# A change to a kernel

A Trainium2 kernel in raw Bass. Each change is traced through the code before it is run; then its result is given, and at the end why.

## The inputs

From the reference program:

~~~python
D_MODEL = 2048
BATCH = 1
SEQ = 256
DEPTH = 1
CHUNK = 64
N_MIXERS = 2
N_RWKV = (DEPTH + N_MIXERS - 1) // N_MIXERS
N_MAMBA = DEPTH // N_MIXERS
RWKV_HEAD = 64
RWKV_HEADS = D_MODEL // RWKV_HEAD
LORA_DECAY = 96
LORA_ICLR = 96
LORA_VALUE = 64
LORA_GATE = 256
GN_EPS = 64e-5
SSM_INNER = 2 * D_MODEL
SSM_HEAD = 64
SSM_HEADS = SSM_INNER // SSM_HEAD
SSM_GROUPS = 8
SSM_HPG = SSM_HEADS // SSM_GROUPS
SSM_STATE = 128
SSM_CONV = 4
SSM_BC = SSM_GROUPS * SSM_STATE
SSM_CONV_DIM = SSM_INNER + 2 * SSM_BC
SSM_PROJ = SSM_INNER + SSM_CONV_DIM + SSM_HEADS
FFN_HIDDEN = 5504
FFN_CONV = 3
RMS_EPS = 1e-6
N_MOD = 6
ATTN_WIDTH = D_MODEL // 2
HEAD_DIM = 64
N_Q_HEADS = ATTN_WIDTH // HEAD_DIM
N_KV_HEADS = 2
GROUP = N_Q_HEADS // N_KV_HEADS
KV_WIDTH = N_KV_HEADS * HEAD_DIM
WINDOW = 128
BLOCK = 128
RNN_WIDTH = D_MODEL - ATTN_WIDTH
RNN_HEAD_DIM = 128
N_RNN_HEADS = RNN_WIDTH // RNN_HEAD_DIM
MIX_WIDTH = ATTN_WIDTH + RNN_WIDTH
D_FF = 4 * D_MODEL
EPS = 1e-6
def setup_inputs(seed=0):
    out = dict(first_inputs(seed))
    for name, value in second_inputs(seed + 1).items():
        if name != "x":
            out[name + "_2"] = value
    return out
def setup_inputs(seed=0):
    import zlib
    import numpy as np
    out = dict(_drawn_inputs(seed))
    spreads = {}
    factors = {'rwkv_w1': 3.418,
     'rwkv_w2': 3.391,
     'rwkv_a0': 2.79,
     'rwkv_ln_b': 8.0,
     'ffn_conv_b': 8.0,
     'rnn_lb_logits_2': 8.0,
     'rnn_norm_gain_2': 2.827,
     'attn_sinks_2': 2.728,
     'attn_out_gain_2': 3.177}
    for name, (base, spread) in spreads.items():
        noise = np.random.default_rng([zlib.crc32(name.encode()), seed]).standard_normal(out[name].shape)
        drawn = base * np.exp(spread * noise) if base else spread * noise
        out[name] = jnp.asarray(drawn.astype(out[name].dtype))
    for name, factor in factors.items():
        out[name] = (out[name] * factor).astype(out[name].dtype)
    return out
~~~

## The kernel

This version passes the check below. Parts that the changes do not touch are left out, as marked.

~~~python
from contextlib import ExitStack
import numpy as np
import concourse.bass as bass
from concourse import mybir
ALU = mybir.AluOpType
ACT = mybir.ActivationFunctionType
AX = mybir.AxisListType.X
F32 = mybir.dt.float32
FR = mybir.dt.float32r
U32 = mybir.dt.uint32
P = 128
T = 256
D = 2048
ND = D // P
# ... lines 15 to 20 left out
KAPPA = float(np.exp(-0.5))
RAWN = 4
WN = 3
# ... lines 24 to 41 left out
class Engine:
# ... lines 43 to 45 left out
    def wait(self, *tokens):
        for t in tokens:
# ... lines 48 to 53 left out
            if self.seen.get(id(sem), 0) < value:
                self.seen[id(sem)] = value
                self.queue.append(lambda e, sem=sem, value=value: e.wait_ge(sem, value))
    def op(self, fn, *tokens, sig=True, chain=None):
        self.wait(*tokens)
        if (self.chained if chain is None else chain) and self.n:
            self.wait((self.sem, self.n))
        if sig:
            self.n += 1
            self.queue.append(lambda e, sem=self.sem: fn(e).then_inc(sem, 1))
            return (self.sem, self.n)
        self.queue.append(fn)
        return None
    def last(self):
        return (self.sem, self.n) if self.n else None
class DmaSem:
    def __init__(self, sem):
        self.sem, self.n = sem, 0
    def start(self, queue, out, in_, *tokens):
        queue.wait(*tokens)
        self.n += 16
        queue.queue.append(lambda e, sem=self.sem: e.dma_start(out, in_).then_inc(sem, 16))
        return (self.sem, self.n)
    def all(self):
        return (self.sem, self.n)
# ... lines 79 to 85 left out
class do:
    def activation(*a, **k):
        return lambda e: e.activation(*a, **k)
    def copy_predicated(*a, **k):
        return lambda e: e.copy_predicated(*a, **k)
    def matmul(*a, **k):
        return lambda e: e.matmul(*a, **k)
    def memset(*a, **k):
        return lambda e: e.memset(*a, **k)
    def reciprocal(*a, **k):
        return lambda e: e.reciprocal(*a, **k)
# ... lines 97 to 102 left out
    def tensor_scalar(*a, **k):
        return lambda e: e.tensor_scalar(*a, **k)
    def tensor_tensor(*a, **k):
        return lambda e: e.tensor_tensor(*a, **k)
# ... lines 107 to 110 left out
def two_blocks(nc, A):
    ctx = ExitStack()
    with ctx:
        def sem(name):
            return ctx.enter_context(nc.semaphore(name))
        def sb(stack, name, shape, dt=F32):
            return stack.enter_context(nc.sbuf_tensor(name, shape, dt))
# ... lines 118 to 123 left out
        def barrier():
            last = [e.last() for e in compute]
            for e in compute:
                e.wait(last)
            return last
        X = sb(ctx, "X", [P, ND, T])
        V = sb(ctx, "V", [P, NVEC])
        C = sb(ctx, "C", [P, NCST])
        MOD = sb(ctx, "MOD", [P, 96])
        BT = sb(ctx, "BT", [P, 96])
        SC = sb(ctx, "SC", [P, 16])
        GA = sb(ctx, "GA", [P, 16])
        GB = sb(ctx, "GB", [P, 16])
        OMKA = sb(ctx, "OMKA", [P, 16])
        STA = sb(ctx, "STA", [P, T])
        RST = sb(ctx, "RST", [P, T])
# ... lines 140 to 147 stand in the diff
            return V[:, at + j:at + j + (size - j if n is None else n)]
        def cst(name):
            at, size = COFF[name]
            return C[:, at:at + size]
        ident, ones, blk = cst("ident"), cst("ones"), cst("blk")
        free = Readers()
        turn = [0]
        kept = free.kept
        def bank():
            assert len(kept) < 8
            while turn[0] % 8 in kept:
# ... lines 159 to 161 left out
            kept.add(b)
            return b
        raw_sem = [DmaSem(sem(f"s_raw{i}")) for i in range(RAWN)]
        stream = []
# ... lines 166 to 168 left out
        def issue():
# ... lines 170 to 174 left out
            for dst, src in stream[i]["parts"]:
                landed[i] = raw_sem[slot].start(sp, dst(RAW[0], slot), src, raw_free[slot])
        RAW = [None]
        phase_end = [0]
        ring = {"WH": None, "WL": None, "free": [None] * WN}
        converted = [0]
        chunk_of = {}
        acc_free = [None, None]
        ada_count = [0]
# ... lines 184 to 190 stand in the diff
                j = kc * 2 + kk
                src = RAW[0][:, slot, kk * 1024:(kk + 1) * 1024]
                if j == 0:
                    tok = dve.op(do.tensor_scalar(ACC[:, ab, :], src, SC[:, j:j + 1], None, ALU.mult),
                                 landed[i], acc_free[ab])
                else:
                    tok = dve.op(do.scalar_tensor_tensor(
                        out=ACC[:, ab, :], in0=src, scalar=SC[:, j:j + 1], in1=ACC[:, ab, :],
                        op0=ALU.mult, op1=ALU.add), landed[i])
            raw_free[slot] = tok
            if kc == 7:
                b = bank()
                for m in range(8):
                    t = pe.op(do.matmul(banks[b][:, m:m + 1], ACC[:, ab, m * P:(m + 1) * P], ones[:, 0:1],
                                        start=True, stop=True), tok, free[b], sig=(m == 7))
                acc_free[ab] = t
                ada_done.append((b, t, piece))
        def ada_finish():
            while ada_done:
                b, t, piece = ada_done.pop(0)
                free[b] = mod_tok[piece] = dve.op(do.tensor_tensor(
                    MOD[:, 8 * piece:8 * piece + 8], banks[b][:, 0:8], BT[:, 8 * piece:8 * piece + 8],
                    ALU.add), t)
        ada_done = []
        def convert_next():
            i = converted[0]
            converted[0] += 1
            item = stream[i]
# ... lines 219 to 223 left out
            else:
# ... lines 225 to 227 left out
                WH, WL = ring["WH"], ring["WL"]
# ... lines 229 to 263 left out
        def gemm(groups, acts, ready, evac, hooks=None, limit=None):
            used = {}
            for g, chunks in enumerate(groups):
                nt = chunks[0]["width"] // P
                bs = [bank() for _ in range(nt)]
                last_k = chunks[-1]["ks"][-1]
                for ci, ch in enumerate(chunks):
                    want = min(ch["number"] + 3, limit)
                    while converted[0] < len(stream) and not all(
# ... lines 273 to 276 left out
                    WH, WL = ring["WH"], ring["WL"]
                    for kk, k in enumerate(ch["ks"]):
                        for t in range(nt):
                            o = kk * width + t * P
                            pe.op(do.matmul(
                                banks[bs[t]][:, :], WH[:, w, o:o + P], acts(k), start=(k == 0), stop=False),
                                wtok, ready[k], free[bs[t]], sig=False)
                            tok = pe.op(do.matmul(
                                banks[bs[t]][:, 0:T], WL[:, w, o:o + P], acts(k)[:, 0:T], start=False,
                                stop=(k == last_k)), sig=(t == nt - 1 and kk == len(ch["ks"]) - 1) or k == last_k)
                            if k == last_k:
                                used[t] = tok
# ... lines 289 to 299 stand in the diff
            for _ in range(RAWN):
                issue()
        def start_rings(stack, tag):
            ring["WH"] = sb(stack, f"WH{tag}", [P, WN, 2048], FR)
            ring["WL"] = sb(stack, f"WL{tag}", [P, WN, 2048], FR)
# ... lines 305 to 314 stand in the diff
            return dve.op(do.tensor_tensor(dst[:, T:2 * T], src, dst[:, 0:T].bitcast(F32),
                                                    ALU.subtract), hi, *tokens)
        mx_free = [None] * 3
        mx_n = [0]
        def next_mx():
            i = mx_n[0] % 3
            mx_n[0] += 1
            return i
        def rms(tiles, ready, n, out, eps):
            b = bank()
            for j, src in enumerate(tiles):
                i = next_mx()
                s = act.op(do.activation(MX[:, i, :], src, ACT.Square),
                           ready[j], mx_free[i])
                tok = mx_free[i] = pe.op(do.matmul(
                    banks[b][:, 0:T], ones, MX[:, i, :], start=(j == 0), stop=(j == len(tiles) - 1)),
                    s, free[b])
            free[b] = t = dve.op(do.tensor_scalar(STA[:, :], banks[b][:, 0:T], 1.0 / n, eps,
                                                           ALU.mult, ALU.add), tok)
            t = act.op(do.activation(STA[:, :], STA[:, :], ACT.Sqrt), t)
            return dve.op(do.reciprocal(out, STA[:, :]), t)
        wr, wo_ = A["rwkv_w_rkv"], A["rwkv_w_o"][0]
        quads = [[(4 * g, 4)] for g in range(4)]
        g_r, g_k, g_v = (plan_gemm(wr[0, i], quads, list(range(ND))) for i in range(3))
        g_o = plan_gemm(wo_, quads, list(range(ND)))
        thirds = [(0, 15), (15, 29), (29, 43)]
        g_f = []
        for a, b in thirds:
            segs = [[(i, min(2, b - i)), (NF + i, min(2, b - i))] for i in range(a, b, 2)]
            g_f.append((plan_gemm(A["ffn_w_in"][0], segs, list(range(ND))),
                        plan_gemm(A["ffn_w_out"][0], quads, list(range(a, b)))))
        segs = [[(i, min(4, NP_ - i))] for i in range(0, NP_, 4)]
        g_p = plan_gemm(A["w_in_2"][0], segs, list(range(ND)))
        g_o2 = plan_gemm(A["w_out_2"][0], quads, list(range(ND)))
        g_m = []
        for q in range(4):
            segs = [[(i, 4)] for i in range(16 * q, 16 * q + 16, 4)]
            g_m.append((plan_gemm(A["w_up_2"][0], segs, list(range(ND))),
                        plan_gemm(A["w_down_2"][0], quads, list(range(16 * q, 16 * q + 16)))))
        def flat(plan):
            return [c for chunks in plan for c in chunks]
        def end_of(plan):
            return plan[-1][-1]["number"] + 1
        for piece in range(4):
            stream += plan_ada(piece)
# ... lines 360 to 369 stand in the diff
        end_f = len(stream)
        stream += flat(g_p)
        end_p = len(stream)
        stream += flat(g_o2)
        for f1, f2 in g_m:
            stream += flat(f1) + flat(f2)
        s_first = DmaSem(sem("s_first"))
        s_first.start(act, V[:, :], A["vecs"])
        s_first.start(act, C[:, :], A["csts"])
        first = s_first.all()
        st_a = ExitStack()
# ... lines 381 to 383 left out
        SG = sb(st_a, "SG", [P, 2, T])
        K = sb(st_a, "K", [P, ND, T])
        st_raw = ExitStack()
        start_raw(st_raw, "a", end_r)
        s_x = DmaSem(sem("s_x"))
        s_x.start(act, X[:, :, :], A["x"])
        xtok = s_x.all()
        act.op(do.activation(SC[:, :], vec("c"), ACT.Silu), first)
        dve.op(do.tensor_tensor(BT[:, :], vec("ada_b"), vec("ada_table"), ALU.add), first)
        dve.op(do.tensor_scalar(OMKA[:, :], vec("rwkv_k_a"), -1.0, 1.0, ALU.mult, ALU.add))
        dve.wait(act.last())
# ... lines 395 to 445 left out
        free[bl[0]] = act.op(do.activation(TH[:, :], banks[bl[0]][0:96, 0:T], ACT.Tanh), t)
        free[bl[2]] = act.op(do.activation(SG[:, 0, :], banks[bl[2]][:, 0:T], ACT.Sigmoid))
        free[bl[3]] = act.op(do.activation(SG[:, 1, :], banks[bl[3]][:, 0:T], ACT.Sigmoid))
        free[bl[1]] = act.op(do.activation(AL[:, :], banks[bl[1]][0:96, 0:T], ACT.Copy))
# ... lines 450 to 455 left out
        def mix_tile(which, j, pe_tok=None):
# ... lines 457 to 459 left out
            ready[j] = mx_free[i] = split(MX[:, i, :], XA[:, j, :], mt, pe_tok)
        for j in range(ND):
            mix_tile(0, j)
        def mix_hooks(which):
            def hook(ci):
                def f(tok):
                    for j in range(4 * ci, 4 * ci + 4):
                        mix_tile(which, j, tok)
# ... lines 468 to 470 left out
            return XA[:, k, :]
        gemm(g_r, xa, list(ready), evac_to(lambda g, t: R[:, 4 * g + t, :]), mix_hooks(1), end_of(g_v))
        gemm(g_k, xa, list(ready), evac_to(lambda g, t: K[:, 4 * g + t, :]), mix_hooks(2), end_of(g_v))
        gemm(g_v, xa, list(ready), evac_to(lambda g, t: HV[:, 4 * g + t, 1:T + 1]), None, end_of(g_v))
        ada_finish()
        barrier()
# ... lines 477 to 485 stand in the diff
        BKD = sb(st_s, "BKD", [P, 8, 2, 128])
        AD = sb(st_s, "AD", [P, 8, 128])
        TS = sb(st_s, "TS", [P, 8, 64])
        QS = sb(st_s, "QS", [P, 8, 64])
        WS = sb(st_s, "WS", [P, 8, 64])
        WD = sb(st_s, "WD", [P, 8, 128])
        RS = sb(st_s, "RS", [P, 4, 64])
# ... lines 493 to 516 stand in the diff
        lmask, istack, gmask = cst("lmask"), cst("istack"), cst("gmask")
        def b2(x):
            return x[:, :].rearrange("p (i t) -> p i t", i=2)
        def b8(x):
            return x[:, :].rearrange("p (g t) -> p g t", g=8)
        def halves(x):
# ... lines 523 to 555 stand in the diff
            t5 = pool.op(do.tensor_tensor(pm[:, :], cum[:, :], sig[:, :], ALU.subtract), t4)
            t7 = act.op(do.activation(pp[:, :], cum[:, :], ACT.Exp, scale=-KAPPA), t4)
            yield
            t6 = free[bn] = dve.op(do.tensor_scalar(kp[:, :], banks[bn][:, :], 1e-24, None, ALU.max), t3)
            t8 = act.op(do.activation(pm[:, :], pm[:, :], ACT.Exp, scale=-KAPPA), t5)
            t9 = act.op(do.activation(cum[:, :], cum[:, :], ACT.Exp, scale=KAPPA), t5)
            t10 = act.op(do.activation(kp[:, :], kp[:, :], ACT.Sqrt), t6)
            yield
            DM, DC = s["DM"], s["DC"]
            ends = b8(pp)[:, :, 63:64]
            dve.op(do.tensor_tensor(DM[:, :, :], ends.to_broadcast([P, 8, 2]),
# ... lines 567 to 573 stand in the diff
            tka = pool.op(do.tensor_tensor(sig[:, :], kk[:, :], a_[:, :], ALU.mult), dve.last(), tas)
            yield
            for i in range(2):
                t = dve.op(do.tensor_scalar(b2(kp)[:, i, :], b2(a_)[:, i, :], vec("rwkv_k_a", j0 + i, 1),
                                            OMKA[:, j0 + i:j0 + i + 1], ALU.mult, ALU.add), tas)
            tkp = pool.op(do.tensor_tensor(b2(kp), K[:, j0:j0 + 2, :], b2(kp), ALU.mult), t)
            tar = dve.op(do.scalar_tensor_tensor(out=AR[:, :, 0:64], in0=b8(kk), scalar=-1.0, in1=b8(pm),
# ... lines 581 to 591 stand in the diff
                    in1=b2(kp)[:, i, :], op0=ALU.mult, op1=ALU.mult))
            bt_ = []
            for gg in range(2):
                bt = bank()
                for m in range(4):
                    t = pe.op(do.transpose(banks[bt][:, m * P:(m + 1) * P], BK[:, 4 * gg + m, :], ident),
                              free[bt], tbk, sig=(m == 3))
                bt_.append((bt, t))
            yield
            for gg, (bt, t) in enumerate(bt_):
                free[bt] = m_["bkt"] = act.op(do.activation(
                    BKT[:, 4 * gg:4 * gg + 4, :], banks[bt][:, :].rearrange("p (m n) -> p m n", m=4),
                    ACT.Copy), t)
            for gg in range(4):
# ... lines 606 to 612 stand in the diff
                    GM[:, 4 * gg:4 * gg + 4, :], banks[bg][:, :].rearrange("p (m n) -> p m n", m=4),
                    gmask[:, None, :].to_broadcast([P, 4, 128]), ALU.mult), tg)
            bb, bv = bank(), bank()
            tb = pe.op(do.matmul(banks[bb][:, :], blk, BO[:, :], start=True, stop=True), tb, free[bb])
            for g in range(4):
# ... lines 618 to 624 stand in the diff
                                                          ALU.mult), tb)
            bvv = banks[bv][:, :].rearrange("p (g n) -> p g n", g=4)
            act.op(do.activation(UV[0:64, :, 0, :], bvv[0:64], ACT.Copy), tv)
            free[bv] = m_["uv"] = act.op(do.activation(UV[64:128, :, 1, :], bvv[64:128], ACT.Copy))
# ... lines 629 to 639 stand in the diff
            for lv in range(6):
# ... lines 641 to 647 stand in the diff
                tw = free[bw] = dve.op(do.tensor_tensor(
                    WS[:, :, :], b8(banks[bw]), mask[:, None, :].to_broadcast([P, 8, 64]), ALU.mult), t)
                act.op(do.activation(WD[0:64, :, 0:64], WS[0:64, :, :], ACT.Copy), tw)
                twd = act.op(do.activation(WD[64:128, :, 64:128], WS[64:128, :, :], ACT.Copy))
                if lv == 0:
                    tT = dve.op(do.tensor_tensor(TS[:, :, :], WS[:, :, :],
                                                 istack[:, None, :].to_broadcast([P, 8, 64]), ALU.add))
                elif lv < 5:
                    bT = bank()
                    for m in range(8):
                        t = pe.op(do.matmul(banks[bT][:, m * 64:(m + 1) * 64], QD[:, m, :], WS[:, m, :],
                                            start=True, stop=True), tw, tqd, free[bT], sig=(m == 7))
                    yield
                    tT = free[bT] = dve.op(do.tensor_tensor(TS[:, :, :], b8(banks[bT]), TS[:, :, :], ALU.add), t)
                bQ = bank()
                for m in range(8):
                    rhs = istack if lv == 0 else QS[:, m, :]
                    t = pe.op(do.matmul(banks[bQ][:, m * 64:(m + 1) * 64], WD[:, m, :], rhs, start=True,
                                        stop=True), twd, free[bQ], tQ, sig=(m == 7))
# ... lines 667 to 679 stand in the diff
            for c in range(4):
                par, cp = c % 2, c // 2
                u0 = 64 if par == 0 else 0
                u1 = u0 + 64
                bu = bank()
                for i in range(2):
                    g = i * 4 + c
                    if c:
                        pe.op(do.matmul(banks[bu][u0:u1, i * P:(i + 1) * P], AR[:, g, 0:64], SD[:, i, :],
                                        start=True, stop=False, skip_group_check=True), tsd, free[bu], sig=False)
                    for h in range(2):
                        t = pe.op(do.matmul(
                            banks[bu][u0:u1, i * P + h * 64:i * P + h * 64 + 64], GM[:, 2 * g + h, 0:64],
                            UV[:, 2 * i + cp, par, h * 64:h * 64 + 64], start=(c == 0), stop=True,
                            skip_group_check=True),
                            m_["uv"], m_["zu"], m_["gm"], free[bu])
                yield
                t = free[bu] = act.op(do.activation(
                    RS[u0:u1, :, :], banks[bu][u0:u1, 0:256].rearrange("p (m n) -> p m n", m=4), ACT.Copy), t)
# ... lines 699 to 708 left out
                if c < 3:
                    bs_ = bank()
                    for i in range(2):
                        for h in range(2):
                            t = pe.op(do.matmul(
                                banks[bs_][64 * h:64 * h + 64, i * 64:i * 64 + 64],
                                BKT[:, 4 * i + c, h * 64:h * 64 + 64],
                                UV[:, 2 * i + cp, par, h * 64:h * 64 + 64], start=True, stop=True),
                                tu, m_["bkt"], free[bs_])
                for i in range(2):
                    g = i * 4 + c
                    if c:
                        pe.op(do.matmul(yv[:, i, c, :], SD[:, i, :], AR[:, g, 64:128], start=True, stop=False,
                                        skip_group_check=True), free[by], sig=False)
                    for h in range(2):
                        ty = pe.op(do.matmul(
                            yv[64 * h:64 * h + 64, i, c, :], UV[:, 2 * i + cp, par, h * 64:h * 64 + 64],
                            GM[:, 2 * g + h, 64:128], start=(c == 0), stop=True, skip_group_check=True),
                            tu, free[by])
                yield
                if c < 3:
                    dec = s["DC"][:, c:8:4, None].to_broadcast([P, 2, 64])
                    dm = s["DM"][:, c:8:4, :, None].to_broadcast([P, 2, 2, 64])
                    sv = banks[bs_][:, 0:128].rearrange("p (i n) -> p i n", i=2)
                    if c:
                        free[bs_] = dve.op(do.tensor_tensor(STT[:, :, :], sv, ST[:, :, :], ALU.add), t)
                    else:
                        free[bs_] = dve.op(do.tensor_copy(STT[:, :, :], sv), t)
                    tsd = dve.op(do.tensor_tensor(
# ... lines 738 to 789 stand in the diff
        st_a.close()
        st_b = ExitStack()
        XB = sb(st_b, "XB", [P, ND, 2 * T], FR)
        FA = sb(st_b, "FA", [P, 15, 2 * T], FR)
        UT = sb(st_b, "UT", [P, 4, T + 2])
# ... lines 795 to 797 left out
        utz = pool.op(do.memset(UT[:, :, 0:2], 0.0))
        def residual(gain, mod):
            n = D
            rt = rms([R[:, j, :] for j in range(ND)], [dve.last()] * ND, n, RST[:, :], 1e-6)
            if mod is None:
# ... lines 803 to 806 left out
            for j in range(ND):
                i = next_mx()
                dve.op(do.tensor_tensor(MX[:, i, :], R[:, j, :], RST[:, :], ALU.mult), mx_free[i])
                mx_free[i] = t = dve.op(do.scalar_tensor_tensor(
                    out=X[:, j, :], in0=MX[:, i, :], scalar=GB[:, j:j + 1], in1=X[:, j, :],
# ... lines 812 to 814 left out
        def prenorm(dst, xt, gain, bias):
            rms([X[:, j, :] for j in range(ND)], xt, D, RST[:, :], 1e-6)
            out = []
            for j in range(ND):
                i = next_mx()
                t = dve.op(do.tensor_tensor(MX[:, i, :], X[:, j, :], RST[:, :], ALU.mult),
                           mx_free[i])
                g = gain[:, j:j + 1]
                if bias is None:
                    t = act.op(do.activation(MX[:, i, :], MX[:, i, :], ACT.Copy, scale=g), t)
                else:
                    bb = bias[:, j:j + 1]
                    t = act.op(do.activation(
                        MX[:, i, :], MX[:, i, :], ACT.Identity, scale=g, bias=bb), t)
                t = mx_free[i] = split(MX[:, i, :], dst[:, j, :], t, pe.last())
                out.append(t)
            return out
        lim = end_of(g_f[-1][1])
        ready = [split(R[:, j, :], XB[:, j, :]) for j in range(ND)]
        def xb(k):
            return XB[:, k, :]
        gemm(g_o, xb, ready, evac_to(lambda g, t: R[:, 4 * g + t, :]), None, lim)
        xt = residual(vec("norm_mix_post"), MOD[:, 32:48])
        dve.op(do.tensor_scalar(GA[:, :], MOD[:, 64:80], 1.0, None, ALU.add))
        dve.op(do.tensor_tensor(GA[:, :], GA[:, :], vec("norm_ffn_pre"), ALU.mult))
        ready = prenorm(XB, xt, GA, MOD[:, 48:64])
# ... lines 841 to 896 stand in the diff
        XC = sb(st_d, "XC", [P, ND, 2 * T], FR)
        start_raw(st_d, "c", end_p)
        start_rings(st_d, "c")
        ready = prenorm(XC, [None] * ND, vec("mix_pre_gain_2"), None)
        gemm(g_p, lambda k: XC[:, k, :], ready, evac_to(lambda g, t: PJ[:, 4 * g + t, :]), None, end_of(g_p))
        barrier()
        st_d.close()
        st_e = ExitStack()
# ... lines 905 to 912 left out
        bi = s_bi.start(pool, BI[:, :, :], A["alibi"])
# ... lines 914 to 917 left out
        act.op(do.activation(KD[0:64, 0, 0, :], PJ[0:64, 8, :], ACT.Copy), kz)
# ... lines 919 to 1075 left out
        for j in range(8):
# ... lines 1077 to 1093 left out
            dve.op(do.reciprocal(STA[:, :], STA[:, :]), t)
            dve.op(do.tensor_tensor(o, o, STA[:, :], ALU.mult))
            dve.op(do.scalar_tensor_tensor(out=o, in0=o, scalar=vec("rnn_norm_gain_2"), in1=G[:, j, :],
                                                    op0=ALU.mult, op1=ALU.mult), tgs)
        barrier()
        st_f.close()
        st_c.close()
        st_g = ExitStack()
# ... lines 1102 to 1104 left out
        start_raw(st_g, "d", len(stream))
# ... lines 1106 to 1109 left out
        ready = [split(R[:, j, :], XD[:, j, :]) for j in range(ND)]
        gemm(g_o2, xd, ready, evac_to(lambda g, t: R[:, 4 * g + t, :]), None, lim)
        xt = residual(vec("mix_post_gain_2"), None)
        ready = prenorm(XD, xt, vec("mlp_pre_gain_2"), None)
        um_n = [0]
        um_free = [None] * 4
# ... lines 1116 to 1131 stand in the diff
        s_out = DmaSem(sem("s_out"))
        done = s_out.start(sp, A["out"], X[:, :, :], dve.last())
        sp.wait(done)
        st_g.close()
        assert issued[0] == len(stream) == converted[0]
        block = ctx.enter_context(nc.Block())
# ... lines 1138 to 1145 left out
def constants():
# ... lines 1147 to 1169 left out
    m64 = np.ones((P, 512), f)
# ... lines 1171 to 1198 left out
def kernel(**inputs):
# ... lines 1200 to 1203 left out
    A = {n: nc.dram_tensor(f"in_{n}", a.shape, mybir.dt.from_np(a.dtype), kind="ExternalInput").ap()
         for n, a in arrays.items()}
    A["out"] = nc.dram_tensor("out_x", (P, ND, T), F32, kind="ExternalOutput").ap()
# ... lines 1207 to 1210 left out
~~~

## The check

Each version is built for the chip and then run in the instruction-level simulator with its race detector on. The run must end, and the outputs must be finite and agree with the reference within bounds. A version can fail by a data race, a semaphore race, a deadlock, NaN or inf, wrong values, a read of memory that it has not written, or a refusal by the build. The simulator fills memory that was never written with NaN and refuses most reads of bytes that still belong to an earlier tile. The race detector takes semaphore waits and drains, with what follows from them, as order. Queue order serves between TensorE's matmuls and transposes, except in the row-tile case below; on another engine it does not order a compute instruction's write after an earlier compute instruction's read, whatever the distance. It also counts as data races, when nothing orders them, two engines on one PSUM bank and 32-partition quadrant, reads included; two matmuls from different row tiles of one tiling mode into one bank and quadrant; and two Pool instructions in which different Q7 cores both read or both write the same 16 partitions, the cores being counted from each operand's start partition. A wait on an engine's compute instruction covers its earlier compute instructions. Most reads of SBUF or PSUM bytes last written under another tensor's name are refused, padding included.

## Change 1, to the kernel above

~~~diff
--- before.py
+++ after.py
@@ -140,8 +140,6 @@
         MX = sb(ctx, "MX", [P, 3, T])
         XX = sb(ctx, "XX", [P, 3, T])
         R = sb(ctx, "R", [P, ND, T])
-        st_acc = ExitStack()
-        ACC = sb(st_acc, "ACC", [P, 2, 1024])
         banks = [ctx.enter_context(nc.psum_tensor(f"ps{i}", [P, 512], F32)) for i in range(8)]
         def vec(name, j=0, n=None):
             at, size = VOFF[name]
@@ -184,7 +182,7 @@
         mod_tok = [None] * 12
         def ada_item(i, item):
             slot = i % RAWN
-            piece, kc = item["piece"], item["kc"]
+            piece, kc, ACC = item["piece"], item["kc"], ring["ACC"]
             ab = piece % 2
             tok = None
             for kk in range(2):
@@ -289,11 +287,18 @@
                     ring["free"][w] = tok
                     if hooks and (g, ci) in hooks:
                         hooks[(g, ci)](tok)
-                for t in range(nt):
-                    free[bs[t]] = evac(g, t, banks[bs[t]], used[t])
+                interleave(*[evac(g, t, bs[t], used[t]) for t in range(nt)])
             return tok
+        def interleave(*streams):
+            streams = [x for x in streams if x is not None]
+            while streams:
+                for x in list(streams):
+                    if next(x, "end") == "end":
+                        streams.remove(x)
         def start_raw(stack, tag, end):
             RAW[0] = sb(stack, f"RAW{tag}", [P, RAWN, 2048])
+            if tag in "ab":
+                ring["ACC"] = sb(stack, f"ACC{tag}", [P, 2, 1024])
             for i in range(RAWN):
                 raw_free[i] = [e.last() for e in compute]
             phase_end[0] = end
@@ -305,10 +310,11 @@
             last = [e.last() for e in compute]
             ring["free"] = [last] * WN
         def evac_to(dst):
-            def evac(g, t, ps, tok):
+            def evac(g, t, b, tok):
                 d = dst(g, t)
-                a = act.op(do.activation(d, ps[:, 0:T], ACT.Copy), tok)
-                return dve.op(do.tensor_tensor(d, ps[:, T:2 * T], d, ALU.add), a)
+                a = act.op(do.activation(d, banks[b][:, 0:T], ACT.Copy), tok)
+                free[b] = dve.op(do.tensor_tensor(d, banks[b][:, T:2 * T], d, ALU.add), a)
+                yield
             return evac
         def split(src, dst, *tokens):
             hi = act.op(do.activation(dst[:, 0:T], src, ACT.Copy), *tokens)
@@ -360,10 +366,10 @@
         rest = [x for piece in range(4, 12) for x in plan_ada(piece)]
         order = flat(g_r) + flat(g_k) + flat(g_v)
         for n, c in enumerate(order):
-            stream += [c] + ([rest.pop(0)] if n % 4 != 3 else [])
+            stream += [c] + ([rest.pop(0)] if n % 6 != 5 else [])
         end_r = len(stream)
         for n, c in enumerate(flat(g_o)):
-            stream += [c] + ([rest.pop(0)] if n % 4 != 3 else [])
+            stream += [c] + ([rest.pop(0)] if n % 2 else [])
         order = [c for f1, f2 in g_f for c in flat(f1) + flat(f2)]
         for n, c in enumerate(order):
             stream += [c] + ([rest.pop(0)] if rest and n % 2 else [])
@@ -477,9 +483,9 @@
         st_r.close()
         st_raw.close()
         st_s = ExitStack()
-        W2 = sb(st_s, "W2", [96, 2, 256])
-        A2 = sb(st_s, "A2", [96, 2, 256])
-        G2 = sb(st_s, "G2", [P, 2, 2, 256])
+        W2 = sb(st_s, "W2", [96, 256])
+        A2 = sb(st_s, "A2", [96, 256])
+        G2 = sb(st_s, "G2", [P, 2, 256])
         M64 = sb(st_s, "M64", [P, 512])
         sig, cum, pm, pp, a_, kk, kp = [sb(st_s, f"b{i}", [P, 512]) for i in range(7)]
         BK = sb(st_s, "BK", [P, 8, 128])
@@ -493,24 +499,23 @@
         ST = sb(st_s, "ST", [P, 2, 64])
         STT = sb(st_s, "STT", [P, 2, 64])
         SD = sb(st_s, "SD", [P, 2, 128])
-        Y1 = sb(st_s, "Y1", [P, 512])
-        Y2 = sb(st_s, "Y2", [P, 512])
+        Y1, Y2 = (z[:, 0:2, :].rearrange("p i t -> p (i t)") for z in (MX, XX))
         sets = [{n: sb(st_s, f"{n}{q}", shape) for n, shape in (
             ("AR", [P, 8, 128]), ("GM", [P, 16, 128]), ("BKT", [P, 8, 128]), ("UV", [P, 4, 2, 128]),
-            ("BO", [P, 512]), ("QD", [P, 8, 128]), ("DM", [P, 8, 2]), ("DC", [P, 8]))} for q in range(2)]
+            ("BO", [P, 512]), ("DM", [P, 8, 2]), ("DC", [P, 8]))} for q in range(3)]
+        QDS = [sb(st_s, f"QD{q}", [P, 8, 128]) for q in range(2)]
         s_m = DmaSem(sem("s_m"))
         s_lw = [DmaSem(sem(f"s_lw{i}")) for i in range(2)]
         m64 = s_m.start(pool, M64[:, :], A["m64"])
-        lw_free = [None, None]
-        def load_lora(b):
-            q = b % 2
-            s_lw[q].start(pool, W2[:, q, :], A["rwkv_w2"][0, :, 256 * b:256 * b + 256], lw_free[q])
-            s_lw[q].start(pool, A2[:, q, :], A["rwkv_a2"][0, :, 256 * b:256 * b + 256])
-            s_lw[q].start(pool, G2[:, q, :, :],
-                          A["rwkv_g2"][0, :, 256 * b:256 * b + 256].rearrange("(i p) n -> p i n", p=P))
-        load_lora(0)
-        load_lora(1)
-        for z in (BKD, AD, WD, sets[0]["QD"], sets[1]["QD"], RS):
+        def load_wa(b, *tokens):
+            s_lw[0].start(pool, W2[:, :], A["rwkv_w2"][0, :, 256 * b:256 * b + 256], *tokens)
+            s_lw[0].start(pool, A2[:, :], A["rwkv_a2"][0, :, 256 * b:256 * b + 256])
+        def load_g(b, *tokens):
+            s_lw[1].start(pool, G2[:, :, :],
+                          A["rwkv_g2"][0, :, 256 * b:256 * b + 256].rearrange("(i p) n -> p i n", p=P), *tokens)
+        load_wa(0)
+        load_g(0)
+        for z in (BKD, AD, WD, QDS[0], QDS[1], RS):
             view = z[:, :, :, :] if z is BKD else z[:, :, :]
             pool.op(do.memset(view, 0.0))
         barrier()
@@ -523,33 +528,36 @@
             return x[:, :].rearrange("p (g c t) -> p g c t", g=4, c=2)
         made = [{} for _ in range(8)]
         def stage_a(b):
-            s, q, j0, m_ = sets[b % 2], b % 2, 2 * b, made[b]
+            s, q, j0, m_ = sets[b % 3], b % 2, 2 * b, made[b]
             AR, GM, BKT, UV, BO = s["AR"], s["GM"], s["BKT"], s["UV"], s["BO"]
-            lw = s_lw[q].all()
+            lw = s_lw[0].all()
+            prev = made[b - 1] if b else {}
+            done = made[b - 3].get("end") if b > 2 else None
             bz = bank()
             for i in range(2):
-                tz = pe.op(do.matmul(banks[bz][:, i * T:(i + 1) * T], W2[:, q, i * P:(i + 1) * P],
+                tz = pe.op(do.matmul(banks[bz][:, i * T:(i + 1) * T], W2[:, i * P:(i + 1) * P],
                                      TH[:, :], start=True, stop=True), lw, free[bz])
             for i in range(2):
                 ts = act.op(do.activation(b2(sig)[:, i, :], banks[bz][:, i * T:(i + 1) * T], ACT.Sigmoid,
-                                          bias=vec("rwkv_w0", j0 + i, 1)), tz, dve.last(), pool.last())
+                                          bias=vec("rwkv_w0", j0 + i, 1)), tz, prev.get("bk"), pool.last())
             free[bz] = ts
             ba = bank()
             for i in range(2):
-                ta = pe.op(do.matmul(banks[ba][:, i * T:(i + 1) * T], A2[:, q, i * P:(i + 1) * P],
+                ta = pe.op(do.matmul(banks[ba][:, i * T:(i + 1) * T], A2[:, i * P:(i + 1) * P],
                                      AL[:, :], start=True, stop=True), lw, free[ba])
-            m_["lora"] = ta
             for i in range(2):
                 tas = act.op(do.activation(b2(a_)[:, i, :], banks[ba][:, i * T:(i + 1) * T], ACT.Sigmoid,
                                            bias=vec("rwkv_a0", j0 + i, 1)), ta)
             free[ba] = tas
             yield
+            if b < 7:
+                load_wa(b + 1, ta)
             for i in range(2):
                 t1 = dve.op(do.tensor_scalar(b2(kk)[:, i, :], K[:, j0 + i, :], vec("rwkv_k_k", j0 + i, 1),
                                              None, ALU.mult), pool.last())
             t2 = act.op(do.activation(kp[:, :], kk[:, :], ACT.Square), t1, pool.last())
             t4 = dve.op(do.tensor_tensor_scan(cum[:, :], M64[:, :], sig[:, :], 0.0, ALU.mult, ALU.add),
-                        ts, m64, act.last())
+                        ts, m64)
             yield
             bn = bank()
             t3 = pe.op(do.matmul(banks[bn][:, :], blk, kp[:, :], start=True, stop=True), t2, free[bn])
@@ -567,7 +575,7 @@
                                     blk[:, None, 0:128:64].to_broadcast([P, 8, 2]), ALU.mult), t7)
             dve.op(do.tensor_copy(DC[:, :, None], ends))
             dve.op(do.tensor_tensor(AR[:, :, 64:128], R[:, j0:j0 + 2, :].rearrange("p i (c t) -> p (i c) t", c=4),
-                                    b8(pp), ALU.mult), pe.last())
+                                    b8(pp), ALU.mult), done)
             yield
             dve.op(do.reciprocal(kp[:, :], kp[:, :]), t10)
             dve.op(do.tensor_tensor(kk[:, :], kk[:, :], kp[:, :], ALU.mult))
@@ -581,11 +589,11 @@
                                                  op0=ALU.mult, op1=ALU.mult), t8)
             yield
             bkv = BK[:, :, :].rearrange("p (g c) (s n) -> p g (c s) n", c=2, s=2)
-            dve.op(do.tensor_tensor(bkv[:, :, 1:3, :], halves(sig), halves(cum), ALU.mult), t9, tka, act.last())
-            tbk = dve.op(do.tensor_tensor(bkv[:, :, 0:4:3, :], halves(kp), halves(cum), ALU.mult), tkp)
-            yield
-            act.op(do.activation(BKD[0:64, :, 0, :], BK[0:64, :, :], ACT.Copy), tbk, pe.last())
-            tbd = act.op(do.activation(BKD[64:128, :, 1, :], BK[64:128, :, :], ACT.Copy))
+            dve.op(do.tensor_tensor(bkv[:, :, 1:3, :], halves(sig), halves(cum), ALU.mult), t9, tka, prev.get("g"), prev.get("bkd"))
+            tbk = m_["bk"] = dve.op(do.tensor_tensor(bkv[:, :, 0:4:3, :], halves(kp), halves(cum), ALU.mult), tkp)
+            yield
+            act.op(do.activation(BKD[0:64, :, 0, :], BK[0:64, :, :], ACT.Copy), tbk, prev.get("g"))
+            tbd = m_["bkd"] = act.op(do.activation(BKD[64:128, :, 1, :], BK[64:128, :, :], ACT.Copy))
             for i in range(2):
                 tb = dve.op(do.scalar_tensor_tensor(
                     out=b2(BO)[:, i, :], in0=R[:, j0 + i, :], scalar=vec("rwkv_r_k", j0 + i, 1),
@@ -606,7 +614,7 @@
                 bg = bank()
                 for m in range(4):
                     g, h = 2 * gg + m // 2, m % 2
-                    tg = pe.op(do.matmul(banks[bg][:, m * P:(m + 1) * P], BKD[:, g, h, :], AR[:, g, :],
+                    tg = m_["g"] = pe.op(do.matmul(banks[bg][:, m * P:(m + 1) * P], BKD[:, g, h, :], AR[:, g, :],
                                          start=True, stop=True), tbd, tar, free[bg], sig=(m == 3))
                 yield
                 free[bg] = m_["gm"] = dve.op(do.tensor_tensor(
@@ -618,7 +626,7 @@
                 tv = pe.op(do.transpose(
                     banks[bv][:, g * P:(g + 1) * P],
                     HV[:, j0 + g // 2, 1 + P * (g % 2):1 + P * (g % 2) + P], ident), free[bv])
-            zu = pool.op(do.memset(UV[64:128, :, 0, :], 0.0), pe.last(), act.last())
+            zu = pool.op(do.memset(UV[64:128, :, 0, :], 0.0), done)
             zu = pool.op(do.memset(UV[0:64, :, 1, :], 0.0))
             yield
             free[bb] = m_["bo"] = dve.op(do.tensor_tensor(b2(BO), b2(banks[bb]), HV[:, j0:j0 + 2, 1:T + 1],
@@ -629,11 +637,14 @@
             m_["zu"] = zu
             yield
         def stage_t(b):
-            s, m_ = sets[b % 2], made[b]
-            GM, QD = s["GM"], s["QD"]
+            m_ = made[b]
+            GM, QD = sets[b % 3]["GM"], QDS[b % 2]
+            before = made[b - 1]["ad"] if b else None
+            done = made[b - 2]["end"] if b > 1 else None
             gv = GM[:, :, :].rearrange("p (g c h) n -> p g c h n", c=2, h=2)
             adv = AD[:, :, :].rearrange("p (g h) n -> p g h n", h=2)
-            act.op(do.activation(adv[64:128, :, :, 64:128], gv[64:128, :, 0, :, 0:64], ACT.Copy), m_["gm"], pe.last())
+            act.op(do.activation(adv[64:128, :, :, 64:128], gv[64:128, :, 0, :, 0:64], ACT.Copy), m_["gm"],
+                   before)
             tad = act.op(do.activation(adv[0:64, :, :, 0:64], gv[0:64, :, 1, :, 0:64], ACT.Copy))
             yield
             tT = tQ = tqd = None
@@ -641,7 +652,7 @@
                 bw = bank()
                 for m in range(8):
                     rhs = istack if lv == 0 else TS[:, m, :]
-                    t = pe.op(do.matmul(banks[bw][:, m * 64:(m + 1) * 64], AD[:, m, :], rhs, start=True,
+                    t = m_["ad"] = pe.op(do.matmul(banks[bw][:, m * 64:(m + 1) * 64], AD[:, m, :], rhs, start=True,
                                         stop=True), tad, free[bw], tT, sig=(m == 7))
                 yield
                 mask = lmask[:, 64 * lv:64 * lv + 64]
@@ -667,13 +678,13 @@
                 yield
                 old = istack[:, None, :].to_broadcast([P, 8, 64]) if lv == 0 else QS[:, :, :]
                 tQ = free[bQ] = dve.op(do.tensor_tensor(QS[:, :, :], b8(banks[bQ]), old, ALU.add), t)
-                act.op(do.activation(QD[0:64, :, 0:64], QS[0:64, :, :], ACT.Copy), tQ, pe.last())
+                act.op(do.activation(QD[0:64, :, 0:64], QS[0:64, :, :], ACT.Copy), tQ, done)
                 tqd = act.op(do.activation(QD[64:128, :, 64:128], QS[64:128, :, :], ACT.Copy))
             m_["qd"] = tqd
             yield
         def stage_s(b):
-            s, q, j0, m_ = sets[b % 2], b % 2, 2 * b, made[b]
-            AR, GM, BKT, UV, BO, QD = s["AR"], s["GM"], s["BKT"], s["UV"], s["BO"], s["QD"]
+            s, q, j0, m_ = sets[b % 3], b % 2, 2 * b, made[b]
+            AR, GM, BKT, UV, BO, QD = s["AR"], s["GM"], s["BKT"], s["UV"], s["BO"], QDS[q]
             by = bank()
             yv = banks[by][:, :].rearrange("p (i c t) -> p i c t", i=2, c=4)
             ts_ = tsd = None
@@ -738,52 +749,43 @@
                         SD[:, :, :].rearrange("p i (h n) -> p i h n", h=2),
                         STT[:, :, None, :].to_broadcast([P, 2, 2, 64]), dm, ALU.mult), ty)
                     dve.op(do.tensor_tensor(ST[:, :, :], STT[:, :, :], dec, ALU.mult))
-            tc = free[by] = act.op(do.activation(Y1[:, :], banks[by][:, :], ACT.Copy), ty, dve.last())
+            tc = free[by] = act.op(do.activation(Y1, banks[by][:, :], ACT.Copy), ty,
+                                              made[b - 1]["y"] if b else None)
+            m_["end"] = ty
             bg, bm = bank(), bank()
             for i in range(2):
                 for k in range(2):
                     tg = pe.op(do.matmul(
-                        banks[bg][:, i * T:(i + 1) * T], G2[:, q, k, i * P:(i + 1) * P], SG[:, k, :],
-                        start=(k == 0), stop=(k == 1)), s_lw[q].all(), free[bg])
-            lw_free[q] = tg
-            t = pe.op(do.matmul(banks[bm][:, :], blk, Y1[:, :], start=True, stop=True), tc, free[bm])
-            if b + 2 < 8:
-                load_lora(b + 2)
-            yield
+                        banks[bg][:, i * T:(i + 1) * T], G2[:, k, i * P:(i + 1) * P], SG[:, k, :],
+                        start=(k == 0), stop=(k == 1)), s_lw[1].all(), free[bg])
+            t = pe.op(do.matmul(banks[bm][:, :], blk, Y1, start=True, stop=True), tc, free[bm])
+            yield
+            if b < 7:
+                load_g(b + 1, tg)
             t = free[bm] = dve.op(do.scalar_tensor_tensor(
-                out=Y1[:, :], in0=banks[bm][:, :], scalar=-1.0 / 64, in1=Y1[:, :], op0=ALU.mult,
+                out=Y1, in0=banks[bm][:, :], scalar=-1.0 / 64, in1=Y1, op0=ALU.mult,
                 op1=ALU.add), t)
-            t = act.op(do.activation(Y2[:, :], Y1[:, :], ACT.Square), t)
+            t = act.op(do.activation(Y2, Y1, ACT.Square), t)
             bm = bank()
-            t = pe.op(do.matmul(banks[bm][:, :], blk, Y2[:, :], start=True, stop=True), t, free[bm])
-            yield
-            t = free[bm] = dve.op(do.tensor_scalar(Y2[:, :], banks[bm][:, :], 1.0 / 64, 64e-5,
+            t = pe.op(do.matmul(banks[bm][:, :], blk, Y2, start=True, stop=True), t, free[bm])
+            yield
+            t = free[bm] = dve.op(do.tensor_scalar(Y2, banks[bm][:, :], 1.0 / 64, 64e-5,
                                                    ALU.mult, ALU.add), t)
-            t = act.op(do.activation(Y2[:, :], Y2[:, :], ACT.Sqrt), t)
-            yield
-            dve.op(do.reciprocal(Y2[:, :], Y2[:, :]), t)
-            t = dve.op(do.tensor_tensor(Y1[:, :], Y1[:, :], Y2[:, :], ALU.mult))
+            t = act.op(do.activation(Y2, Y2, ACT.Sqrt), t)
+            yield
+            dve.op(do.reciprocal(Y2, Y2), t)
+            t = dve.op(do.tensor_tensor(Y1, Y1, Y2, ALU.mult))
             for i in range(2):
                 t = act.op(do.activation(
-                    b2(Y1)[:, i, :], b2(Y1)[:, i, :], ACT.Identity, scale=vec("rwkv_ln_w", j0 + i, 1),
+                    (Y1.rearrange("p (i t) -> p i t", i=2))[:, i, :], (Y1.rearrange("p (i t) -> p i t", i=2))[:, i, :], ACT.Identity, scale=vec("rwkv_ln_w", j0 + i, 1),
                     bias=vec("rwkv_ln_b", j0 + i, 1)), t)
             yield
-            dve.op(do.tensor_tensor(Y1[:, :], Y1[:, :], BO[:, :], ALU.add), t)
-            free[bg] = dve.op(do.tensor_tensor(R[:, j0:j0 + 2, :], b2(banks[bg]), b2(Y1), ALU.mult), tg)
-            yield
-        def interleave(*streams):
-            streams = [x for x in streams if x is not None]
-            while streams:
-                for x in list(streams):
-                    if next(x, "end") == "end":
-                        streams.remove(x)
-        def one_after_other(*streams):
-            for x in streams:
-                yield from x
+            dve.op(do.tensor_tensor(Y1, Y1, BO[:, :], ALU.add), t)
+            free[bg] = m_["y"] = dve.op(do.tensor_tensor(R[:, j0:j0 + 2, :], b2(banks[bg]), (Y1.rearrange("p (i t) -> p i t", i=2)), ALU.mult), tg)
+            yield
         interleave(stage_a(0))
         for r in range(8):
-            other = ([stage_s(r - 1)] if r else []) + ([stage_a(r + 1)] if r < 7 else [])
-            interleave(stage_t(r), one_after_other(*other))
+            interleave(stage_t(r), stage_s(r - 1) if r else None, stage_a(r + 1) if r < 7 else None)
         interleave(stage_s(7))
         barrier()
         st_s.close()
@@ -841,56 +843,61 @@
         def accumulate(first):
             if first:
                 return evac_to(lambda g, t: R[:, 4 * g + t, :])
-            def evac(g, t, ps, tok):
+            def evac(g, t, b, tok):
                 d = R[:, 4 * g + t, :]
-                dve.op(do.tensor_tensor(d, ps[:, 0:T], d, ALU.add), tok)
-                return dve.op(do.tensor_tensor(d, ps[:, T:2 * T], d, ALU.add))
+                dve.op(do.tensor_tensor(d, banks[b][:, 0:T], d, ALU.add), tok)
+                free[b] = dve.op(do.tensor_tensor(d, banks[b][:, T:2 * T], d, ALU.add))
+                yield
             return evac
         ut_n = [0]
         ut_free = [None] * 4
         cv_free = [None] * 4
         cwo = VOFF["ffn_conv_w"][0]
         cbo = VOFF["ffn_conv_b"][0]
-        for (a, b), (f1, f2) in zip(thirds, g_f):
-            fready = [None] * (b - a)
+        for (a, a_end), (f1, f2) in zip(thirds, g_f):
+            fready = [None] * (a_end - a)
             held = {}
-            def evac(g, t, ps, tok):
+            def evac(g, t, b, tok):
+                ps = banks[b]
                 i0 = a + 2 * g
-                nt = min(2, b - i0)
+                nt = min(2, a_end - i0)
                 tile = i0 + t if t < nt else NF + i0 + t - nt
                 u = ut_n[0] % 4
                 ut_n[0] += 1
                 x = act.op(do.activation(UT[:, u, 2:T + 2], ps[:, 0:T], ACT.Copy), tok, ut_free[u], utz)
-                f = dve.op(do.tensor_tensor(UT[:, u, 2:T + 2], ps[:, T:2 * T], UT[:, u, 2:T + 2],
+                f = free[b] = dve.op(do.tensor_tensor(UT[:, u, 2:T + 2], ps[:, T:2 * T], UT[:, u, 2:T + 2],
                                                      ALU.add), x)
+                yield
                 val = t >= nt
                 w = [V[:, cwo + 86 * s + tile:cwo + 86 * s + tile + 1] for s in range(3)]
                 y = CVR[:, u, :]
                 x = act.op(do.activation(y, UT[:, u, 2:T + 2], ACT.Identity, scale=w[2],
                                                   bias=V[:, cbo + tile:cbo + tile + 1]), f, cv_free[u])
+                yield
                 dve.op(do.scalar_tensor_tensor(out=y, in0=UT[:, u, 1:T + 1], scalar=w[1], in1=y,
                                                         op0=ALU.mult, op1=ALU.add), x)
                 x = ut_free[u] = dve.op(do.scalar_tensor_tensor(
                     out=y, in0=UT[:, u, 0:T], scalar=w[0], in1=y, op0=ALU.mult, op1=ALU.add))
+                yield
                 if not val:
                     x = act.op(do.activation(y, y, ACT.Silu), x)
                     held[i0 + t] = (y, x)
                 else:
+                    yield
                     gate, gt = held.pop(i0 + t - nt)
                     x = dve.op(do.tensor_tensor(y, gate, y, ALU.mult), gt)
+                    yield
                     k = i0 + t - nt - a
                     x = fready[k] = split(y, FA[:, k, :], x, pe_before[0])
                     cv_free[u] = x
                     for uu in range(4):
                         cv_free[uu] = x
-                return f
             pe_before = [pe.last()]
             gemm(f1, xb, ready, evac, None, lim)
             gemm(f2, lambda k: FA[:, k, :], fready, accumulate(a == 0), None, lim)
         xt = residual(vec("norm_ffn_post"), MOD[:, 80:96])
         barrier()
         st_b.close()
-        st_acc.close()
         st_c = ExitStack()
         PJ = sb(st_c, "PJ", [P, NP_, T])
         st_d = ExitStack()
@@ -1116,16 +1123,18 @@
         for q, (f1, f2) in enumerate(g_m):
             fready = [None] * 16
             before = pe.last()
-            def evac(g, t, ps, tok):
+            def evac(g, t, b, tok):
+                ps = banks[b]
                 u = um_n[0] % 4
                 um_n[0] += 1
                 y = UM[:, u, :]
                 x = act.op(do.activation(y, ps[:, 0:T], ACT.Copy), tok, um_free[u])
-                f = dve.op(do.tensor_tensor(y, ps[:, T:2 * T], y, ALU.add), x)
+                free[b] = dve.op(do.tensor_tensor(y, ps[:, T:2 * T], y, ALU.add), x)
+                yield
                 x = dve.op(do.scalar_tensor_tensor(out=y, in0=y, scalar=0.0, in1=y, op0=ALU.max,
                                                             op1=ALU.mult))
                 um_free[u] = fready[4 * g + t] = split(y, FB[:, 4 * g + t, :], x, before)
-                return f
+                yield
             gemm(f1, xd, ready, evac, None, lim)
             gemm(f2, lambda k: FB[:, k, :], fready, accumulate(q == 0), None, lim)
         residual(vec("mlp_post_gain_2"), None)
~~~

### Trace

1. The hunks, in order.
 - ACC leaves its own stack; `start_raw` allocates it as `ring["ACC"]` for tags "a" and "b".
 - `gemm` now interleaves evacuation generators, and each sets `free[b]` itself.
 - The stream places ada items by `n % 6 != 5` and `n % 2`.
 - W2, A2 and G2 become single buffers with `load_wa` and `load_g`.
 - Y1 and Y2 become views of MX and XX.
 - Sets go from 2 to 3, and QD gets its own pair.
 - Stages a, t and s trade `.last()` waits for named tokens (`bk`, `bkd`, `g`, `ad`, `end`, `y`).
 - All three stages run interleaved.
 - The FFN and MLP evacuations gain yields.

2. Stream and ACC. Does any piece straddle the phase change, leaving half its sum in the closed ACC? A slot holds 2048 columns, so a 512-wide chunk covers 4 k tiles: 4 chunks per group and 48 in r, k, v. Pieces 4..11 give 64 ada items. `n % 6 != 5` takes 40 of them, which is exactly pieces 4..8. n=47 takes none, so the phase ends on a chunk and item 40 (after n=46) is converted before it. g_o's 16 chunks take 8 items, piece 9; 16 remain for the FFN. Each piece starts with j=0 `tensor_scalar`, which overwrites ACC. No straddle.

3. Is piece 9 complete for MOD[:, 64:80]? Its last item follows g_o's chunk 15. With `want = ch["number"] + 3`, chunk 14 already calls for the first FFN chunk, which lies behind that item. The finishing call before the read is in lines left out.

4. Does the fifth piece overflow `assert len(kept) < 8`? Without an intermediate `ada_finish`, pieces 4..7 would hold four banks, a g_v group four more, and piece 8's `bank()` would meet 8. The old placement finished four pieces here and peaks at 8 without tripping. Whether `convert_next` or the gemm loop drains `ada_done` sits in lines 219-223 and 273-276, left out. The printed lines leave this open, as a build risk.

5. Evacuation. `evac_to` has ACT read columns 0:T, then DVE, waiting on `a`, read T:2T, so no bank is shared at once. `free[b]` takes that last DVE token. In the FFN, a full group uses four distinct u slots: 28%4=0 starts the last two-tile group of the 15-tile third. A gate yields three times, then sets `held` in round 4; a value yields a fourth time and pops in round 5, so no KeyError. `cv_free` for all four ends at the last value's split, a DVE token covering earlier gate reads. Renaming b to `a_end` removes the clash with the bank argument. The MLP's four slots work alike; `um_free` is set before the next group is traced.

6. LoRA loads. load_wa(0) takes s_lw[0] to 32; stage_a(0) waits 32; `load_wa(b + 1, ta)` waits for the last PE read, taking it to 64, and at b=6 to 256. The wait for 32 precedes `ta`, so no increment can slip beneath it. s_lw[1] runs 16, 32, … 128, with `tg` guarding likewise. Both DMAs of a pair must land to reach the full multiple, as the Trainium skill's DMA page requires.

7. Three sets. In round r, t(r), s(r-1) and a(r+1) use three different residues mod 3; for r=3 they are 0, 2, 1. a(b) reuses the set of s(b-3), complete one round earlier. `done` is `end`, that stage's last `ty`, behind its reads of AR, GM, BKT and UV on PE. DVE waits for it before AR; Pool before the UV memset. The u writes to UV are waited for by ty (`tu`), so dropping `act.last()` loses nothing. BKT, GM and the v part of UV wait on newer PE tokens, which cover `end`.

8. Shared scratch of stage a. sig: ACT waits `prev["bk"]` and `pool.last()`, covering the scan, the product into BK, and tka. a_: the same two waits cover its DVE and Pool readers. cum: `act.last()` is gone from t4; but old t7 was waited for by the DM op, t9 by the BK op, and Pool's t5 through t1's `pool.last()`. pm and pp are rewritten after t4, itself after the old DVE readers. kp: t2 waits t1, newer than tbk. BK waits `prev["g"]` (last group's m=3 token, not None, after the transposes) and `prev["bkd"]`; BKD waits `prev["g"]`. All close.

9. Stage t. AD waits `made[b-1]["ad"]`, last set at lv=5, m=7, signalled. QDS[b%2] is reused from b-2; s(b-2) ended in round b-1, so `made[b-2]["end"]` exists. Within a block, tQ waits a bQ matmul queued after bT's QD reads. QS at lv=5 has no bT; bQ waits `twd`, a later ACT token than the QD copies, so the next QS write follows them. QD off-diagonals come from the two memsets before the barrier.

10. Stage s tail. Y1 is MX[:, 0:2, :] viewed as [P, 512]: contiguous 512 floats, written by tc before being read. tc waits `made[b-1]["y"]`, the last reader of Y1, which follows PE's blk read through DVE. Y2's Square follows a DVE token newer than the old Y2 product. No `next_mx` user is printed between the barriers here.

11. Banks across the three streams: t holds one across a yield, a at most two, s `by` plus one more or, once `by` is freed, `bg` and `bm`: at most five of 8. Tokens always name instructions traced earlier, so queue order cannot form a cycle.

12. Space in the s phase: sets 52 to 74 KiB with QD, minus 8 (ACC), 4 (LoRA), 4 (Y): about +6 KiB. The visible tiles come to roughly 205,000 bytes, assuming the unprinted HV, TH and AL sizes from use, against the skill's about 208 KiB usable, leaving some 7.7 KB for V and C. NVEC and NCST are left out, so the total cannot be formed; it is tight.

13. Weighing: the orderings all close on printed lines. The riskiest new access is the reuse of a set by a(b), closed by `done = made[b - 3].get("end")`. The remaining doubts are build refusals, from space or the bank assertion, both resting on unprinted lines. The forecast is a pass.

Verdict before the run: it passes the check (chance of passing: 75 in 100).

### Result

The version passed the check.

## Why change 1 passed

A near version read memory that it had not written, or went out of bounds:

~~~text
RuntimeError: Attempt to read data for sbuf tensor MOD (id: 9) accessed memory that's partially uninitialized
~~~

From that version to this one:

~~~diff
--- before.py
+++ after.py
@@ -367,8 +367,8 @@
         order = flat(g_r) + flat(g_k) + flat(g_v)
         for n, c in enumerate(order):
-            stream += [c] + ([rest.pop(0)] if n % 3 != 2 else [])
+            stream += [c] + ([rest.pop(0)] if n % 6 != 5 else [])
         end_r = len(stream)
         for n, c in enumerate(flat(g_o)):
-            stream += [c] + ([rest.pop(0)] if n % 4 != 3 else [])
+            stream += [c] + ([rest.pop(0)] if n % 2 else [])
         order = [c for f1, f2 in g_f for c in flat(f1) + flat(f2)]
         for n, c in enumerate(order):
~~~

The place most easily broken is the pacing of the `ada` items in the stream. Two counts must hold. `ACC` now belongs to `start_raw`, so a phase must end on whole pieces of 8 items. Pieces 8 and 9 must also be finished before `GA` reads `MOD[:, 64:80]` after `g_o`.

The products `g_r`, `g_k` and `g_v` have 3 x 16 = 48 chunks. `n % 6 != 5` places 40 items, pieces 4 to 8 whole. `n % 2` over the 16 chunks of `g_o` places 8, which is piece 9. That makes 48, the same total as the passing kernel's 36 + 12; there piece 8 straddled the phases, and the separate `st_acc` kept its sum alive.

The near version placed 32 with `n % 3 != 2` and 12 with `n % 4 != 3`, 44 in all. Piece 9 then had 4 of its 8 items, so columns 72 to 79 of `MOD` were unwritten while 64 to 71 could be written. The message says `MOD` was "partially uninitialized"; the read is likely `dve.op(do.tensor_scalar(GA[:, :], MOD[:, 64:80], ...`, since the message names no instruction. The deciding rule, no read of unwritten memory, comes from the check and the message; the count comes from the code.

On a chip. No chip run of this version is shown, and a pass in the simulator leaves that open.

The trace in hindsight. Steps 2 and 3 decided it: 40 items end the first phase on a whole piece, and 8 more complete piece 9 before `MOD[:, 64:80]` is read. 

Step 3 rested on a finishing call in left-out lines, step 4 on a drain of `ada_done` in left-out lines, and step 12 on the unprinted `NVEC` and `NCST`. The pass settles these for this build: the bank assertion did not fire, the space sufficed and piece 9 was finished in time. Step 13 named set reuse as the riskiest access, while the near run shows the item count was also fragile.

To carry over. When work items are re-paced through a shared stream, count the items placed before each phase end and before each first read of their result: whole pieces where the accumulator is freed, and all pieces that the read covers.
